# A change to a kernel

A Trainium2 kernel in raw Bass. Each change is traced through the code before it is run; then its result is given, and at the end why.

## The inputs

From the reference program:

~~~python
D_MODEL = 1024
BATCH = 1
SEQ = 256
DEPTH = 1
CHUNK = 64
HEAD_DIM = 64
N_HEADS_SB = 4
N_HEADS_CH = 8
CONV_CH = 256
CONV_WIDTH = 3
N_PREV_CHUNKS = 8
BAND = (N_PREV_CHUNKS + 1) * CHUNK
REL_CLIP = 128
Q_BLOCK = 128
D_SB = N_HEADS_SB * HEAD_DIM
D_CH = N_HEADS_CH * HEAD_DIM
D_MIX = D_SB + D_CH + CONV_CH
D_IN = 3 * D_SB + 3 * D_CH + 3 * CONV_CH
N_OUT_GROUPS = D_MIX // HEAD_DIM
D_FF = ((8 * D_MODEL // 3 + 255) // 256) * 256
EPS = 1e-6
GMLP_WIDTH = 768
GMLP_GROUPS = 4
GMLP_GROUP_DIM = GMLP_WIDTH // GMLP_GROUPS
GMLP_CHUNK = 128
HEADS_PER_GROUP = 4
DILATED_GROUPS = ((128, 1), (512, 4), (2048, 16))
N_ATTN_GROUPS = 3
N_ATTN_HEADS = N_ATTN_GROUPS * HEADS_PER_GROUP
ATTN_WIDTH = N_ATTN_HEADS * HEAD_DIM
ATTN_OUT_WIDTH = HEADS_PER_GROUP * HEAD_DIM
ATTN_BLOCK = 128
ROPE_THETA = 500000.0
ROT_DIM = HEAD_DIM // 4
N_BRANCHES = 2
IN_WIDTH = 2 * GMLP_WIDTH + 3 * ATTN_WIDTH + N_BRANCHES * D_MODEL
D_FF_2 = 2816
_drawn_inputs = setup_inputs
def setup_inputs(seed=0):
    out = dict(first_inputs(seed))
    for name, value in second_inputs(seed + 1).items():
        if name != "x":
            out[name + "_2"] = value
    return out
def setup_inputs(seed=0):
    import zlib
    import numpy as np
    out = dict(_drawn_inputs(seed))
    spreads = {}
    factors = {'q_norm_w': 4.219,
     'k_norm_w': 5.337,
     'out_norm_w': 3.388,
     'ffn_norm_w': 4.665,
     'mix_norm_g_2': 7.198,
     'gmlp_norm_g_2': 27.676,
     'ffn_norm_g_2': 16.537,
     'conv_b_2': 47.222,
     'final_norm_g_2': 8.111,
     'b_spatial_2': 3.419}
    for name, (base, spread) in spreads.items():
        noise = np.random.default_rng([zlib.crc32(name.encode()), seed]).standard_normal(out[name].shape)
        drawn = base * np.exp(spread * noise) if base else spread * noise
        out[name] = __import__('jax').numpy.asarray(drawn.astype(out[name].dtype))
    for name, factor in factors.items():
        out[name] = (out[name] * factor).astype(out[name].dtype)
    return out
~~~

## The kernel

This version passes the check below. Parts that the changes do not touch are left out, as marked.

~~~python
import concourse.bass as bass
from concourse import mybir
import numpy as np
F32 = mybir.dt.float32
F32R = mybir.dt.float32r
I32 = mybir.dt.int32
ALU = mybir.AluOpType
ACT = mybir.ActivationFunctionType
AX = mybir.AxisListType
D = 1024
FF = 2816
NF = FF // 128
KT = D // 128
EPS = 1e-6
BIG = 1.0e30
HOLD = 4
WARM = 9
LAST = 640
UNIT = 1024
XT = 264
GROUPS_1 = [(0, 512), (512, 256), (768, 512), (1280, 512), (1792, 512)]
# ... lines 22 to 27 stand in the diff
TWO_PI = 6.283185307179586
TP_HI = round(TWO_PI * 1024) / 1024
TP_LO = TWO_PI - TP_HI
PI_32 = 3.1415925
INV_FREQ = [1.0, 0.1939227432012558, 0.03760603070259094, 0.007292664609849453, 0.0014142135623842478,
            0.00027424818836152554, 5.3182957344688475e-05, 1.0313385246263351e-05]
TURNS = {8: -1.6105975943630455, 16: 2.3772461169130457, 24: -0.8939688666801969}
# ... lines 35 to 37 left out
def ffn_steps():
    steps = [("up", 0)]
    for f in range(NF):
        steps.append(("gu" if f >= 4 else "g", f))
        if 0 <= f - 3 < NF - HOLD:
            steps.append(("dn", f - 3))
    return steps + [("dn", f) for f in range(NF - HOLD, NF)]
def merge_steps():
    steps = [("gate", d) for d in range(GATES_AHEAD)]
    for d in range(KT):
        if d + GATES_AHEAD < KT:
            steps.append(("gate", d + GATES_AHEAD))
        steps.append(("br", d))
        if 0 <= d - HOLD:
            steps.append(("out", d - HOLD))
    return steps + [("out", d) for d in range(KT - HOLD, KT)]
def weight_units():
    units = []
    def tiles(name, c0):
        units.append([(name, k, c0, 128) for k in range(KT)])
    def groups(name, cols):
        for c0, w in cols:
            per = UNIT // w
            for k in range(0, KT, per):
                units.append([(name, k + i, c0, w) for i in range(per)])
    def ffn(gate, up, up0, down):
        for what, f in ffn_steps():
            if what == "up":
                groups(up, [(up0, 512)])
            elif what == "dn":
                units.append([(down, f, 0, D)])
            else:
                tiles(gate, f * 128)
                if what == "gu":
                    tiles(up, up0 + f * 128)
# ... lines 73 to 79 stand in the diff
    for c in range(6):
        tiles("w_in_2", c * 128)
    for what, d in merge_steps():
        if what == "gate":
            for b in range(2):
                tiles("w_in_2", GATE_COLS + b * D + d * 128)
        elif what == "br":
# ... lines 87 to 95 left out
    def done(self, *name):
        self.count += 1
        self.also(*name)
        return self.sem, 1
    def also(self, *name):
        assert not name or self.value.setdefault(name, self.count) == self.count, name
    def of(self, *name):
        return self.sem, self.value[name] if self.counted else 0
# ... lines 104 to 107 left out
        self.engine, self.had = engine, {}
    def wait_ge(self, sem, value):
        if self.had.get(sem.name, 0) < value:
            self.had[sem.name] = value
            self.engine.wait_ge(sem, value)
class Count:
    def then_inc(self, sem, value):
        return self
    def wait_ge(self, sem, value):
        return self
# ... lines 118 to 124 left out
def by64(ap):
    return ap.rearrange("p (g d) -> p g d", d=64)
def over64(ap):
    return ap.unsqueeze(2).broadcast_to([128, ap.shape[1], 64])
def half_cols(hf):
    return slice(hf * 512, hf * 512 + 512)
GROUP_1 = [0, 4, 6, 10, 14]
CONV = 18
OUT_1 = 24
# ... lines 134 to 153 left out
def two_block_program(nc, T, out):
# ... lines 155 to 179 left out
    xsq = at((M.lo + 511) // 512 * 512, "xsq", [128, KT, 256])
    xres = M("xres", [128, 2, D])
    xa_at = M.lo
    xa = M("xa", [128, KT, 2, 256], F32R)
    xa_h, xa_l = xa[:, :, 0, :], xa[:, :, 1, :]
    xb_at = M.lo
    xb = M("xb", [128, KT, 2, 256], F32R)
    xb_h, xb_l = xb[:, :, 0, :], xb[:, :, 1, :]
    first = at(xb_at, "first", [128, KT, XT + 512])
# ... lines 189 to 196 left out
    N = Arena(phase)
# ... lines 198 to 204 left out
    vb = N("vb", [128, 2, 512])
# ... lines 206 to 220 left out
    wk = [N(f"wk{i}", [128, 384]) for i in range(8)]
# ... lines 222 to 224 left out
    yt = [N(f"yt{i}", [128, 512]) for i in range(2)]
    sq = [N(f"sq{i}", [128, 512]) for i in range(2)]
# ... lines 227 to 236 left out
    rden = N("rden", [128, 16])
# ... lines 238 to 260 left out
    N = Arena(C.lo)
# ... lines 262 to 282 left out
    pb = [nc.alloc_psum_tensor(f"bank{i}", [128, 512], F32) for i in range(8)]
# ... lines 284 to 287 left out
    s_first = [semaphore(f"first{k}") for k in range(KT)]
# ... lines 289 to 334 left out
        for hf in range(2):
# ... lines 336 to 345 left out
    def tensor(e):
        w = Waits(e)
        def mm(o, l, r, start, stop):
            return e.matmul(o, l, r, start=start, stop=stop)
# ... lines 350 to 353 left out
        def tr(o, i):
            return e.transpose(o, i, ident[:, :])
# ... lines 356 to 377 left out
        for k in range(KT):
# ... lines 379 to 384 left out
            for t in range(2):
                mm(pb[t][:, :], xa_l[:, k, t * 128:t * 128 + 128], h, False, False)
            w.wait_ge(*dve.of("lo", u, i))
            for t in range(2):
                m = mm(pb[t][:, :], xa_h[:, k, t * 128:t * 128 + 128], l, False, k == KT - 1)
# ... lines 390 to 401 left out
        def sb_transposes():
            w.wait_ge(*dve.of("qk", 1))
            w.wait_ge(*pool.of("ident"))
            for half_, bank in ((0, 4), (1, 5)):
                for b in range(2):
                    for t in range(2):
                        c, i = b * 256 + t * 128, half_ * 256 + b * 128
                        m = tr(pb[bank][:, c:c + 128], qa[:, t, i:i + 128])
                m.then_inc(*pe.done("sbT", half_))
        def sb_scores(b):
            w.wait_ge(*act.of("sb qT"))
            w.wait_ge(*dve.of("sb kT"))
            for i in range(2):
# ... lines 415 to 417 left out
                mm(pb[bank][:, 0:256], k[:, 0:128], q, True, True)
                m = mm(pb[bank][:, 256:384], k[:, 128:256], q[:, 128:256], True, True)
                m.then_inc(*pe.done("sb score", 2 * b + i))
        def sb_after(b):
            for i in range(2):
# ... lines 423 to 426 left out
                mm(o[:, 0:384], tri_r[:, :], hi[:, :], True, False)
                mm(o[:, 128:256], negs_r[:, :], hi[:, 256:384], False, False)
                w.wait_ge(*dve.of("Ll", h))
                mm(o[:, 0:384], tri_r[:, :], lo[:, :], False, False)
                mm(o[:, 128:256], negs_r[:, :], lo[:, 256:384], False, True).then_inc(*pe.done("after", h))
        def sb_out(b):
            if b == 0:
                w.wait_ge(*act.of("rbc"))
            for k in range(2):
                for i in range(2):
                    h, gm = 2 * b + i, wk[4 * i + 3]
                    w.wait_ge(*act.of("weight", h))
                    o = pb[7][64 * i:64 * i + 64, 256 * b + 128 * k:256 * b + 256]
                    m = mm(o, va[:, k, h * 64:h * 64 + 64], gm[:, 256 * k:256 + 128 * k], k == 0, k == 1)
            m.then_inc(*pe.done("sb out", b))
        def spread_rows():
# ... lines 443 to 445 left out
            mm(pb[7][:, 0:256], negs_r[:, :], dgr_h[:, :], True, False)
            mm(pb[7][:, 0:256], negs_r[:, :], dgr_l[:, :], False, True).then_inc(*pe.done("rows"))
        def ch_transposes(src, n, freed):
            for hf in range(2):
                bank = 4 + hf
                w.wait_ge(*freed(hf))
                for b in range(2):
                    for t in range(2):
                        c, i = b * 256 + t * 128, (2 * hf + b) * 128
                        m = tr(pb[bank][:, c:c + 128], src[:, t, i:i + 128])
# ... lines 456 to 458 left out
        for t in range(2):
            m = mm(pb[7][:, t:t + 1], xsq[:, 0, t * 128:t * 128 + 128], ones[:, 0:1], True, True)
# ... lines 461 to 486 left out
        mm(pb[6][:, :], blk_r[:, :], sb_hl[0][:, :], True, False)
        mm(pb[6][:, :], blk_r[:, :], sb_hl[1][:, :], False, True).then_inc(*pe.done("sb sums"))
        w.wait_ge(*dve.of("head norm", 1, 1))
        ch_transposes(kb, 1, lambda hf: act.of("ch qT", hf))
# ... lines 491 to 495 left out
        def ch_score(h):
            b, p0, bank = h // 2, 64 * (h % 2), 4 + h % 2
            q, k = qtb[p0:p0 + 64, b, :], ktb[p0:p0 + 64, b, :]
            w.wait_ge(*dve.of("ch kT", b // 2))
            if h < 2:
                w.wait_ge(*dve.of("ch kT", h % 2))
            else:
                w.wait_ge(*dve.of("ch score", h - 2, 0))
            mm(pb[bank][:, 0:256], q[:, 128:256], k, True, True)
            mm(pb[bank][:, 256:384], q[:, 0:128], k[:, 0:128], True, True).then_inc(*pe.done("ch score", h))
        def ch_probs(h):
            bank, s = 6 + h % 2, wk[h % 4]
            w.wait_ge(*act.of("ch exp", h, 0))
            if h == 0:
                w.wait_ge(*act.of("sb ln"))
            elif h == 1:
# ... lines 512 to 527 stand in the diff
            for b in range(2):
                for t in range(2):
                    m = tr(pb[bank][:, b * 256 + t * 128:b * 256 + t * 128 + 128],
                           y[:, t * 256 + b * 128:t * 256 + b * 128 + 128])
            m.then_inc(*pe.done("ch yT", g))
        conv_unit(0)
        ch_score(0)
        ch_score(1)
        conv_unit(1)
        ch_probs(0)
        ch_probs(1)
        ch_score(2)
# ... lines 540 to 565 stand in the diff
                w.wait_ge(*(act.of("xn", s) if (t, hf) == (1, 0) else dve.of("norm", s, t, hf)))
                w.wait_ge(*freed(hf))
                for i in range(4):
                    c = hf * 512 + i * 128
                    m = tr(pb[bank][:, i * 128:i * 128 + 128], xn[:, c:c + 128])
                m.then_inc(*pe.done("nT", s, t, hf))
        def held_out(s, units, left, freed):
            for i, u in enumerate(units):
                w.wait_ge(*dve.of("lo", u))
                lh, ll, ready = left(i)
                w.wait_ge(*ready)
                for hf in range(2):
                    m = out_unit(u, 0, hf, lh, ll, False, i == HOLD - 1)
                    if i == HOLD - 1:
                        m.then_inc(*pe.done("acc", s, 0, hf))
            for i, u in enumerate(units):
                if i == HOLD - 1:
                    norm_transposes(s, 0, freed)
                lh, ll, ready = left(i)
                for hf in range(2):
                    m = out_unit(u, 1, hf, lh, ll, False, i == HOLD - 1)
                    if i == HOLD - 1:
                        m.then_inc(*pe.done("acc", s, 1, hf))
                if i == HOLD - 1:
                    pe.also("free", u)
                else:
                    m.then_inc(*pe.done("free", u))
        def mix_1(k):
            return xb_h[:, k, :], xb_l[:, k, :], dve.of("y", k)
# ... lines 595 to 601 stand in the diff
                    if k == 0:
                        w.wait_ge(*(act.of("ch pT", 6 + hf) if t else dve.of("ch score", 6 + hf, 0)))
# ... lines 604 to 618 stand in the diff
            for t in range(2):
                for i in range(4):
                    u = base + i
                    if t == 0 and i == 3:
                        norm_transposes(s_in, 1, lambda hf: dve.of("T", s_in, 0, hf))
                    w.wait_ge(*dve.of("lo", u))
# ... lines 625 to 630 left out
                    elif i == 3:
                        m.then_inc(*pe.done("up", n))
            for what, f, u in ffn_plan(base):
                bank = gate_bank(f)
                if what == "dn" and f < NF - HOLD:
# ... lines 636 to 643 left out
                elif what != "dn":
# ... lines 645 to 647 left out
                    elif f < 4:
                        w.wait_ge(*act.of("uf", n, f - 2))
                    elif f < 6:
# ... lines 651 to 654 left out
                    if f == 0:
                        for i in range(2):
                            w.wait_ge(*act.of("ux", n, 1))
                            for j in range(2):
                                for t in range(2):
                                    c = j * 256 + t * 128
                                    m = tr(pb[i][:, c:c + 128], g.ux[t][:, (2 * i + j) * 128:(2 * i + j) * 128 + 128])
# ... lines 662 to 666 left out
        def down(n):
            g = gated[n]
            return lambda i: (g.hh[(NF - HOLD + i) % 6], g.hl[(NF - HOLD + i) % 6], dve.of("hl", n, NF - HOLD + i))
        ffn(1, xa, FFN_1, 1, 2, lambda t: dve.of("conv", 5) if t else act.of("cv ln"))
        held_out(2, range(FFN_1 + 62, FFN_1 + 66), down(1),
                 lambda hf: dve.of("up", 1, NF - 2) if hf else dve.of("gate", 1, NF - 2))
        def group_2(i, n, ts=(0, 1)):
# ... lines 674 to 677 left out
            for t in ts:
# ... lines 679 to 681 left out
                elif n == 0:
# ... lines 683 to 688 left out
        def qk_transposes(src, what, i, bank, freed):
            w.wait_ge(*freed)
            for j in range(2):
                for t in range(2):
                    c = (2 * i + j) * 128
                    m = tr(pb[bank][:, j * 256 + t * 128:j * 256 + t * 128 + 128], src[:, t, c:c + 128])
            m.then_inc(*pe.done(what, i))
        def dl_scores(m):
# ... lines 697 to 700 left out
            for g in range(3):
                c = slice((0, 256, 384)[g], (256, 384, 512)[g])
                keys = slice(0, 256) if g == 0 else slice(t * 128, t * 128 + 128)
                for i in range(2):
                    r = slice(64 * i, 64 * i + 64)
                    if g == 0 and m > 0:
                        w.wait_ge(*dve.of("dl score", m - 1, i))
                    x = mm(pb[4 + 2 * i][:, c], qt[r, 2 * g + p, t * 128:t * 128 + 128], kt[r, 2 * g + p, keys], True, True)
                    if g == 2:
                        x.then_inc(*pe.done("dl score", m, i))
        def dl_probs(m):
            for i in range(2):
                bank = 5 + 2 * i
                w.wait_ge(*dve.of("dl prob", m, i))
                if m > 0:
                    w.wait_ge(*(dve.of("dl pT", m - 1, 1) if i else act.of("dl pT", m - 1, 0)))
                for b in range(4):
                    c = slice(b * 128, b * 128 + 128)
                    x = tr(pb[bank][:, c], sc[i][:, c])
                x.then_inc(*pe.done("dl T", m, i))
        def dl_out(m):
            p, t = DL[m]
            for b, (g, k) in enumerate(((0, 0), (0, 1), (1, t), (2, t))):
                for i in range(2):
                    w.wait_ge(*(dve.of("dl pT", m, 1) if i else act.of("dl pT", m, 0)))
                    c = (4 * g + 2 * p + i) * 64
                    x = mm(pb[3][64 * i:64 * i + 64, p * 256 + t * 128:p * 256 + t * 128 + 128], vtok[:, k, c:c + 64],
                           pt[i][:, b * 128:b * 128 + 128], b == 0, b == 3)
            x.then_inc(*pe.done("dl out", m))
        def token_mix_split(c):
            bank = 4 + c // 2
            w.wait_ge(*dve.of("dl score", 3, c // 4))
            for t in range(2):
                o = (c % 2) * 256 + t * 128
                for j in range(2):
                    c0 = c * 128 + 64 * j
                    mm(pb[bank][64 * j:64 * j + 64, o:o + 128], zv[:, t, c0:c0 + 64], ws[:, c0 // 192, :], True, True)
        def token_mix(i, cs):
            bank = 4 + i
            w.wait_ge(*(act.of("dl pT", 3, 0) if i == 1 else dve.of("dl score", 3, i // 2)))
            for c in cs:
                for t in range(2):
                    o = (c % 2) * 256 + t * 128
                    m = mm(pb[bank][:, o:o + 128], zv[:, t, c * 128:c * 128 + 128], ws[:, c * 128 // 192, :], True, True)
# ... lines 745 to 805 left out
        for what, d, u in merge_plan():
# ... lines 807 to 829 left out
            elif d < KT - HOLD:
                w.wait_ge(*dve.of("lo", u))
                w.wait_ge(*dve.of("m lo", d))
                for t in range(2):
                    for hf in range(2):
                        if d == 0:
                            w.wait_ge(*dve.of(*(("dl pT", 3, 1) if (t, hf) == (1, 1) else ("mixed", 2 * t + hf))))
# ... lines 837 to 842 left out
        for i in range(HOLD):
            u = FFN_2 + 62 + i
            w.wait_ge(*dve.of("lo", u))
            lh, ll, ready = left(i)
            w.wait_ge(*ready)
# ... lines 848 to 851 left out
        for n, (bank, c0, c1) in enumerate(((6, 0, 512), (7, 512, 768), (0, 768, 1024))):
            for i in range(HOLD):
                u = FFN_2 + 62 + i
                lh, ll, ready = left(i)
                if n == 2 and i == 0:
                    w.wait_ge(*dve.of("gate", 2, NF - 1))
                m = mm3(pb[bank][:, 0:c1 - c0], lh[:, 128:256], ll[:, 128:256], whi[u % NH][:, c0:c1], wlo[u % NH][:, c0:c1],
                        n == 2 and i == 0, i == HOLD - 1)
            m.then_inc(*pe.done("end", n))
    def scalar(e):
        w = Waits(e)
        ready = {"unit": 4}
        def op(o, i, f, **options):
            return e.activation(o, i, f, **options)
        def copy(o, i, **options):
            return e.activation(o, i, ACT.Copy, **options)
        def hi_to(n):
            for u in range(ready["unit"], min(n, NU - 1) + 1):
                w.wait_ge(*landed(u))
                if u >= NH:
                    w.wait_ge(*pe.of("free", u - NH))
                copy(whi[u % NH][:, :], raw_of(u)).then_inc(*act.done("hi", u))
                ready["unit"] = u + 1
        e.preload_act_table_set("natural_log_exp_and_others")
        for k in range(KT):
            u, i = k // 2, k % 2
            w.wait_ge(s_first[k], 16)
            copy(xa_h[:, k, :], first[:, k, 0:256], scale=first[:, k, 256:257]).then_inc(*act.done("xhi", k))
            copy(whi[u][:, half_cols(i)], first[:, k, XT:XT + 512]).then_inc(*act.done("hi", u, i))
# ... lines 881 to 884 left out
        def group_1(i, dst):
# ... lines 886 to 889 left out
            for t in range(2):
                scaled = {"scale": rstd[:, t:t + 1]} if i else {}
                copy(dst[:, t, 0:width], pb[2 * (i % 2) + t][:, 0:width], **scaled).then_inc(*act.done("group", i, t))
        def softplus(b):
            for i in range(2):
                zm, sp = wk[4 * i:4 * i + 2]
# ... lines 896 to 901 left out
        def rest_high(b):
            for i in range(2):
                w.wait_ge(*dve.of("g", 2 * b + i))
                copy(L_h[i][:, :], wk[4 * i + 2][:, :]).then_inc(*act.done("Lh", 2 * b + i))
        def weights(b):
            for i in range(2):
                gm = wk[4 * i + 3]
                w.wait_ge(*dve.of("after", 2 * b + i))
                op(gm[:, :], gm[:, :], ACT.Exp).then_inc(*act.done("weight", 2 * b + i))
        def head_squares(n, x):
            for t in range(2):
# ... lines 913 to 915 left out
                op(sq[t][:, :], x[:, t, :], ACT.Square, scale=0.125).then_inc(*act.done("head square", n, t))
# ... lines 917 to 921 left out
        copy(dgr_h[:, :], flat(dgr[:, :, :])).then_inc(*act.done("dgrh"))
        w.wait_ge(*pe.of("sbT", 0))
        copy(flat(qta[:, :, :]), pb[4][:, :], scale=0.125).then_inc(*act.done("sb qT"))
# ... lines 925 to 933 left out
        copy(rbc[:, :], pb[7][:, 0:256]).then_inc(*act.done("rbc"))
# ... lines 935 to 947 left out
        for hf in range(2):
            w.wait_ge(*pool.of("qkg"))
            w.wait_ge(*pe.of("chT", 0, hf))
            copy(flat(qtb[:, 2 * hf:2 * hf + 2, :]), pb[4 + hf][:, :], scale=qkg[:, 0:1]).then_inc(*act.done("ch qT", hf))
        w.wait_ge(*dve.of("head sum", 1, 0))
        w.wait_ge(*pe.of("sb out", 1))
        op(sq[0][:, :], pb[7][:, :], ACT.Square, scale=0.125).then_inc(*act.done())
        w.wait_ge(*act.now())
        copy(sb_hl[0][:, :], sq[0][:, :]).then_inc(*act.done("sb hi"))
        hi_to(22)
        group_1(4, vb)
# ... lines 959 to 961 left out
        op(sq[0][:, :], pb[6][:, :], ACT.Ln, bias=eps[:, 0:1]).then_inc(*act.done("sb ln"))
        w.wait_ge(*act.now())
        op(sq[0][:, :], sq[0][:, :], ACT.Exp, scale=-0.5).then_inc(*act.done("sb root"))
        def conv(n, o):
# ... lines 966 to 968 left out
            copy(o, pb[n % 2][:, 256:512]).then_inc(*act.done("conv", n))
        def ch_exp(h):
            s = wk[h % 4]
            for c, t in ((slice(0, 256), 1), (slice(256, 384), 0)):
                i = h // 4 * 8 + t * 4 + h % 4
                w.wait_ge(*dve.of("ch score", h, t))
                op(s[:, c], s[:, c], ACT.Exp, bias=nmx[:, i:i + 1], scale=-1.0,
                   accum_out=den[:, i:i + 1]).then_inc(*act.done("ch exp", h, t))
# ... lines 977 to 982 stand in the diff
        def ch_finish(g):
            w.wait_ge(*pe.of("ch yT", g))
            for b in range(2):
                k = 2 + 2 * g + b
                copy(xb_h[:, k, :], pb[2 + g][:, b * 256:b * 256 + 256],
                     scale=vec[:, V_ON + k:V_ON + k + 1]).then_inc(*act.done("y", k))
# ... lines 989 to 993 left out
        copy(xb_h[:, 0:2, :], yt[0][:, :].rearrange("p (k t) -> p k t", k=2)).then_inc(*act.done("y", 0))
# ... lines 995 to 1002 left out
        ch_probs(3)
        ch_exp(4)
        ch_exp(5)
        hi_to(26)
        conv(3, cvh[:, 1, :])
        ch_probs(4)
# ... lines 1009 to 1028 stand in the diff
        w.wait_ge(*act.now())
        op(cvf[:, :], cvf[:, :], ACT.Exp, scale=-0.5).then_inc(*act.done("cv root"))
        w.wait_ge(*dve.of("cv scaled", 1))
        copy(xb_h[:, 6:8, :], cvy[:, :, :]).then_inc(*act.done("y", 6))
        ch_finish(1)
        hi_to(OUT_1 + 8)
        def squares(s, t):
            for hf in range(2):
# ... lines 1037 to 1040 left out
                elif s > 1:
                    w.wait_ge(*pe.of("nT", s - 1, 1, hf))
                op(xn[:, c], xres[:, t, c], ACT.Square, scale=1.0 / 32,
                   accum_out=ss[:, 2 * t + hf:2 * t + hf + 1]).then_inc(*act.done("sq", s, t, hf))
        def transposed(s, t, dst):
            for hf in range(2):
                w.wait_ge(*pe.of("nT", s, t, hf))
                copy(dst[:, 4 * hf:4 * hf + 4, 0, t * 128:t * 128 + 128],
                     pb[2 + hf][:, :].rearrange("p (k t) -> p k t", k=4)).then_inc(*act.done("T", s, t, hf))
        def norm(s, u0, dst):
# ... lines 1051 to 1057 left out
            copy(xn[:, 0:512], xn[:, 0:512], scale=rstd[:, 1:2]).then_inc(*act.done("xn", s))
            transposed(s, 1, dst)
            hi_to(u0 + 10)
        norm(1, OUT_1 + 4, xa)
        def ffn(n, base):
            g = gated[n]
            def high(f):
# ... lines 1065 to 1067 left out
                copy(g.hh[f % 6][:, :], g.hx[f % 2][:, :]).then_inc(*act.done("hh", n, f))
# ... lines 1069 to 1086 left out
            copy(g.ux[0][:, :], pb[0][:, :]).then_inc(*act.done("ux", n, 0))
            hi_to(base + 8)
            w.wait_ge(*pe.of("free", base + 3))
            copy(g.ux[1][:, :], pb[1][:, :]).then_inc(*act.done("ux", n, 1))
            for what, f, u in ffn_plan(base):
                bank = gate_bank(f)
                if what == "dn":
                    if f < NF - HOLD:
# ... lines 1095 to 1106 left out
                elif what == "g":
# ... lines 1108 to 1112 left out
                if f == 0:
                    for i in range(2):
                        w.wait_ge(*pe.of("upT", n, i))
                        copy(flat(g.uf[:, 2 * i:2 * i + 2, :]), pb[i][:, :]).then_inc(*act.done("uf", n, i))
                w.wait_ge(*pe.of("free", u))
                copy(g.gr[f % 2][:, :], pb[bank][:, 256:512]).then_inc(*act.done("gate", n, f))
                if what == "gu":
# ... lines 1120 to 1124 left out
                    copy(g.hx[f % 2][:, :], pb[bank + 1][:, 256:512]).then_inc(*act.done("up", n, f))
# ... lines 1126 to 1128 left out
        def group_2(i, func, *parts):
            width = GROUPS_2[i][1]
            w.wait_ge(*pe.of("free", GROUP_2[i] + width // 128 - 1))
            for p, (dst, c0, c1, b0) in enumerate(parts):
# ... lines 1133 to 1141 left out
        def dl_probs(m):
# ... lines 1143 to 1145 left out
            copy(pt[0][:, :], pb[5][:, :]).then_inc(*act.done("dl pT", m, 0))
        def u_high(c):
            w.wait_ge(*pe.of("free", U_2 + c))
            w.wait_ge(*act.of("v square", 1))
            copy(uT[:, c, :], pb[(2, 0, 1, 0, 1, 2)[c]][:, 256:512]).then_inc(*act.done("u", c))
# ... lines 1151 to 1154 left out
        def token_high(i):
            w.wait_ge(*dve.of("token", i))
            copy(xa_h[:, 2 * i:2 * i + 2, :], yy[i][:, :].rearrange("p (k t) -> p k t", k=2)).then_inc(*act.done("token", i))
# ... lines 1158 to 1214 left out
        for what, d, u in merge_plan():
            if what == "gate":
                for b in range(2):
# ... lines 1218 to 1225 left out
                    copy(sg[d % 4][:, 256 * b:256 * b + 256], pb[b][:, 256:512]).then_inc(*act.done("gate sum", d, b))
                    if (d, b) == (0, 0):
                        token_high(1)
            elif what == "br":
# ... lines 1230 to 1233 left out
                for b in range(2):
                    if d:
                        w.wait_ge(*dve.of("m", d - 1))
                    copy(mt[:, 256 * b:256 * b + 256], pb[2 + b][:, 256:512]).then_inc(*act.done("branch", d, b))
# ... lines 1238 to 1240 left out
                copy(mh[d % 6][:, :], mx[d % 2][:, :]).then_inc(*act.done("mh", d))
# ... lines 1242 to 1246 left out
        for hf in range(2):
            c = half_cols(hf)
            w.wait_ge(*dve.of("res", 4, 0, hf))
            op(junk[:, c], xres[:, 0, c], ACT.Square, scale=1.0 / 32, accum_out=ss[:, hf:hf + 1]).then_inc(*act.done("sq", 4, 0, hf))
        w.wait_ge(*dve.of("end weighted", 0, 1))
        w.wait_ge(*pool.of("rstd", 4, 0))
        for hf in range(2):
            c = half_cols(hf)
            copy(xn[:, c], xn[:, c], scale=rstd[:, 0:1]).then_inc(*act.done("end", 0, hf))
        for n, c in ((0, slice(0, 512)), (1, slice(512, 768))):
            w.wait_ge(*dve.of("res", 4, 1, n))
            op(junk[:, c], xres[:, 1, c], ACT.Square, scale=1.0 / 32, accum_out=ss[:, 2 + n:3 + n]).then_inc(*act.done("sq", 4, 1, n))
        w.wait_ge(*dve.of("end weighted", 1, 2))
        w.wait_ge(*pool.of("rstd", 4, 1))
        copy(last[:, LAST:D], last[:, LAST:D], scale=rstd[:, 1:2]).then_inc(*act.done("end", 1, 1))
# ... lines 1262 to 1264 left out
    def vector(e):
        w = Waits(e)
        ready = {"unit": 4}
        def tt(o, a, b, op):
            return e.tensor_tensor(out=o, in0=a, in1=b, op=op)
# ... lines 1270 to 1296 left out
        for i in range(2):
            k = 4 * i
            w.wait_ge(*act.of("square", i))
            tt(xsq[:, k:k + 2, :], xsq[:, k:k + 2, :], xsq[:, k + 2:k + 4, :], ALU.add).then_inc(*dve.done())
            w.wait_ge(*dve.now())
            tt(xsq[:, k, :], xsq[:, k, :], xsq[:, k + 1, :], ALU.add).then_inc(*dve.done())
        w.wait_ge(*dve.now())
        tt(xsq[:, 0, :], xsq[:, 0, :], xsq[:, 4, :], ALU.add).then_inc(*dve.done("square sum"))
# ... lines 1305 to 1308 left out
        def masked(b):
            for i in range(2):
                w.wait_ge(*pool.of("sbmask"))
                w.wait_ge(*pe.of("sb score", 2 * b + i))
                tt(wk[4 * i][:, :], pb[4 + i][:, 0:384], flat(sbmask[:, :, :]), ALU.add).then_inc(*dve.done("zm", 2 * b + i))
        def logs(b):
            for i in range(2):
                zm, sp, L, gm = wk[4 * i:4 * i + 4]
# ... lines 1317 to 1319 left out
        def rest_low(b):
            for i in range(2):
                w.wait_ge(*act.of("Lh", 2 * b + i))
                low(L_l[i][:, :], wk[4 * i + 2][:, :], L_h[i][:, :]).then_inc(*dve.done("Ll", 2 * b + i))
        def after(b):
            for i in range(2):
                gm = wk[4 * i + 3]
                w.wait_ge(*dve.of("g", 2 * b + i))
                w.wait_ge(*pe.of("after", 2 * b + i))
                tt(gm[:, :], pb[4 + i][:, 0:384], gm[:, :], ALU.add).then_inc(*dve.done("after", 2 * b + i))
        def head_sums(n):
            for t in range(2):
                w.wait_ge(*act.of("head square", n, t))
                e.tensor_reduce(hst[:, n, 0, 8 * t:8 * t + 8], by64(sq[t][:, :]), AX.X,
                                ALU.add).then_inc(*dve.done("head sum", n, t))
        def head_scale(n, x):
            w.wait_ge(*pool.of("head root", n))
            for t in range(2):
                tt(by64(x[:, t, :]), by64(x[:, t, :]), over64(hst[:, n, 1, 8 * t:8 * t + 8]),
# ... lines 1339 to 1373 left out
        low(sb_hl[1][:, :], sq[0][:, :], sb_hl[0][:, :]).then_inc(*dve.done("sb lo"))
# ... lines 1375 to 1377 left out
        for hf in range(2):
            w.wait_ge(*pe.of("chT", 1, hf))
            e.tensor_copy(flat(ktb[:, 2 * hf:2 * hf + 2, :]), pb[4 + hf][:, :]).then_inc(*dve.done("ch kT", hf))
        lo_to(23)
        w.wait_ge(*act.of("sb root"))
        for b in range(2):
            c = slice(b * 256, b * 256 + 256)
            stt(yt[0][:, c], pb[7][:, c], vec[:, V_ON + b:V_ON + b + 1], sq[0][:, c], ALU.mult,
# ... lines 1386 to 1388 left out
        def ch_score(h):
            bank, s = 4 + h % 2, wk[h % 4]
            w.wait_ge(*pool.of("bias"))
            w.wait_ge(*pe.of("ch score", h))
            if h >= 4:
                w.wait_ge(*pe.of("ch T", h - 4))
            for c0, c1, m0, t in ((0, 256, 0, 1), (256, 384, 128, 0)):
                i = (h // 4) * 8 + t * 4 + h % 4
                e.tensor_tensor_reduce(s[:, c0:c1], pb[bank][:, c0:c1], bias[:, h, m0:256], -1.0, BIG, ALU.add, ALU.min,
                                       nmx[:, i:i + 1]).then_inc(*dve.done("ch score", h, t))
        def conv_taps(ft):
# ... lines 1400 to 1402 left out
            tt(h, h, cva[:, ft, :], ALU.mult).then_inc(*dve.done())
            w.wait_ge(*act.of("r2bc"))
            w.wait_ge(*dve.now())
            tt(h, h, r2bc[:, :], ALU.mult).then_inc(*dve.done())
# ... lines 1407 to 1411 left out
            stt(cvy[:, ft, 2:256], cvh[:, ft, 0:254], taps[0], cvy[:, ft, 2:256], ALU.mult, ALU.add).then_inc(*dve.done())
            w.wait_ge(*dve.now())
            tt(y, y, rbc[:, :], ALU.mult).then_inc(*dve.done("conv y", ft))
        def conv_gate(ft):
            w.wait_ge(*dve.of("conv", 4 + ft))
            tt(cvy[:, ft, :], cvh[:, ft, :], cvy[:, ft, :], ALU.mult).then_inc(*dve.done("cv out", ft))
# ... lines 1418 to 1426 stand in the diff
            e.tensor_reduce(st[:, g, 0:8], by64(sq[g][:, :]), AX.X, ALU.add).then_inc(*dve.done("ch sum", g))
        def ch_scale(g):
            w.wait_ge(*pool.of("ch root", g))
            w.wait_ge(*dve.of("ch y", g))
            tt(by64(yt[g][:, :]), by64(yt[g][:, :]), over64(st[:, g, 8:16]), ALU.mult).then_inc(*dve.done("ch scaled", g))
        def ch_finish(g):
# ... lines 1433 to 1442 left out
        low(xb_l[:, 0:2, :], yt[0][:, :].rearrange("p (k t) -> p k t", k=2), xb_h[:, 0:2, :]).then_inc(*dve.done("y", 0))
        dve.also("y", 1)
        conv(1, cvh[:, 0, :])
        ch_score(2)
        ch_score(3)
        conv_taps(0)
        lo_to(25)
        conv(2, cva[:, 1, :])
        ch_score(4)
# ... lines 1452 to 1482 stand in the diff
        ch_finish(1)
        lo_to(OUT_1 + 8)
        def residual(s, t):
            for hf in range(2):
                c = half_cols(hf)
                w.wait_ge(*pe.of("acc", s, t, hf))
                tt(xres[:, t, c], pb[4 + 2 * t + hf][:, :], xres[:, t, c], ALU.add).then_inc(*dve.done("res", s, t, hf))
# ... lines 1490 to 1492 left out
        def transposed(s, t, dst):
            for hf in range(2):
                k, o = slice(4 * hf, 4 * hf + 4), slice(t * 128, t * 128 + 128)
# ... lines 1496 to 1498 left out
        def norm(s, u0, slot, landed_rows, dst):
# ... lines 1500 to 1511 left out
            w.wait_ge(*act.of("sq", s, 1, 0))
            tt(xn[:, 0:512], xres[:, 1, 0:512], gain[:, 0:512], ALU.mult).then_inc(*dve.done("weighted", s))
# ... lines 1514 to 1517 left out
        norm(1, OUT_1 + 4, 0, 1, xa)
        def ffn(n, base):
# ... lines 1520 to 1528 left out
            def product(f):
                w.wait_ge(*act.of("uf", n, 1))
                w.wait_ge(*act.of("g", n, f))
                tt(g.hx[f % 2][:, :], g.uf[:, f, :], g.ga[f % 2][:, :], ALU.mult).then_inc(*dve.done("x", n, f))
# ... lines 1533 to 1537 left out
            for what, f, u in ffn_plan(base):
                bank = gate_bank(f)
                if what == "dn":
                    if f < NF - HOLD:
# ... lines 1542 to 1551 left out
                elif what == "g":
# ... lines 1553 to 1557 left out
                if what == "gu":
# ... lines 1559 to 1564 left out
                    tt(x, x, ga, ALU.mult).then_inc(*dve.done("x", n, f))
# ... lines 1566 to 1584 left out
        def dl_probs(m):
# ... lines 1586 to 1588 left out
            e.tensor_copy(pt[1][:, :], pb[7][:, :]).then_inc(*dve.done("dl pT", m, 1))
        def u_join(c):
            join(uT[:, c, :], (2, 0, 1, 0, 1, 2)[c], act.of("u", c)).then_inc(*dve.done("u", c))
        def token_read(i):
# ... lines 1593 to 1595 left out
            for c in (2 * i, 2 * i + 1):
                o = slice((c % 2) * 256, (c % 2) * 256 + 256)
# ... lines 1598 to 1600 left out
        def token_product(i):
            w.wait_ge(*act.of("gelu", i))
            w.wait_ge(*dve.of("mixed", i))
            tt(yy[i][:, :], yy[i][:, :], flat(uT[:, 2 * i:2 * i + 2, :]), ALU.mult).then_inc(*dve.done("token", i))
# ... lines 1605 to 1609 left out
        for i, bank in enumerate((7, 4, 5)):
# ... lines 1611 to 1651 left out
        for what, d, u in merge_plan():
# ... lines 1653 to 1661 left out
            elif what == "br":
# ... lines 1663 to 1668 left out
                tt(mt[:, :], mt[:, :], sg[d % 4][:, :], ALU.mult).then_inc(*dve.done())
                w.wait_ge(*dve.now())
                tt(x, mt[:, 0:256], mt[:, 256:512], ALU.add).then_inc(*dve.done("m", d))
# ... lines 1672 to 1681 left out
        for hf in range(2):
            c = half_cols(hf)
            w.wait_ge(*dve.of("res", 4, 0, hf))
            tt(xn[:, c], xres[:, 0, c], gain[:, c], ALU.mult).then_inc(*dve.done("end weighted", 0, hf))
        for n, (bank, c0, c1) in enumerate(((6, 0, 512), (7, 512, 768), (0, 768, 1024))):
            c, added = slice(c0, c1), slice(c0, D) if n == 1 else slice(c0, c1)
            w.wait_ge(*pe.of("end", n))
            tt(xres[:, 1, added], pb[bank][:, 0:added.stop - c0], xres[:, 1, added], ALU.add).then_inc(*dve.done("res", 4, 1, n))
# ... lines 1690 to 1694 left out
            tt(last[:, c], xres[:, 1, c], gain[:, c], ALU.mult).then_inc(*dve.done("end weighted", 1, n))
# ... lines 1696 to 1698 left out
    def gpsimd(e):
# ... lines 1700 to 1702 left out
        def tt(o, a, b, op):
            return e.tensor_tensor(out=o, in0=a, in1=b, op=op)
# ... lines 1705 to 1734 left out
        tt(qkg[:, :], vec[:, V_QK:V_QK + 1], vec[:, V_QK + 1:V_QK + 2], ALU.mult).then_inc(*pool.done())
# ... lines 1736 to 1746 left out
        for g in range(2):
            w.wait_ge(*dve.of("ch sum", g))
            ts(st[:, g, 0:8], st[:, g, 0:8], EPS, None, ALU.add).then_inc(*pool.done())
            w.wait_ge(*pool.now())
            inv_sqrt(st[:, g, 8:16], st[:, g, 0:8], 8).then_inc(*pool.done("ch root", g))
        def root(s, t):
            w.wait_ge(*act.of("sq", s, t, 1))
# ... lines 1754 to 1766 left out
        for i, step in ((2, 2.0), (3, 8.0)):
# ... lines 1768 to 1772 left out
            tt(rnd[:, :], rnd[:, :], dist[:, :], ALU.subtract).then_inc(*pool.done())
# ... lines 1774 to 1792 left out
        def plus(o, a, b, op=ALU.add):
            w.wait_ge(*pool.now())
            tt(o, a, b, op).then_inc(*pool.done())
# ... lines 1796 to 1838 left out
        def rotate(what, x, h0, h1, copied):
# ... lines 1840 to 1842 left out
            for t in range(2):
# ... lines 1844 to 1848 left out
                tt(m[0], x1, cos, ALU.mult).then_inc(*pool.done())
                tt(m[1], x2, sin, ALU.mult).then_inc(*pool.done())
                tt(m[2], x1, sin, ALU.mult).then_inc(*pool.done())
                tt(m[3], x2, cos, ALU.mult).then_inc(*pool.done())
                w.wait_ge(*pool.now())
                tt(x1, m[0], m[1], ALU.subtract).then_inc(*pool.done())
                tt(x2, m[2], m[3], ALU.add).then_inc(*pool.done(what, t))
# ... lines 1856 to 1865 left out
        w.wait_ge(*act.of("sq", 4, 1, 1))
# ... lines 1867 to 1940 left out
~~~

## The check

Each version is built for the chip and then run in the instruction-level simulator with its race detector on. The run must end, and the outputs must be finite and agree with the reference within bounds. A version can fail by a data race, a semaphore race, a deadlock, NaN or inf, wrong values, a read of memory that it has not written, or a refusal by the build. The simulator fills memory that was never written with NaN and refuses most reads of bytes that still belong to an earlier tile.

## Change 1, to the kernel above

~~~diff
--- before.py
+++ after.py
@@ -22,6 +22,7 @@
 CONV_COLS = [2560, 2816, 2688, 2944, 2304, 2432]
 GROUPS_2 = [(1536, 512), (2048, 512), (2560, 512), (3072, 512), (3584, 256), (768, 512), (1280, 256)]
 GATES_AHEAD = 2
+MIX_ORDER = [0, 1, 2, 3, 6, 7, 4, 5]
 GATE_COLS = 3840
 V_ON, V_QK, V_CW, V_GG, V_C2, V_CB, V_N = 0, 8, 10, 16, 22, 88, 110
 MAGIC = 1.5 * 2.0 ** 23
@@ -73,7 +74,7 @@
     groups("w_in", GROUPS_1)
     for c0 in CONV_COLS:
         tiles("w_in", c0)
-    for k in range(KT):
+    for k in MIX_ORDER:
         units.append([("w_out", k, 0, D)])
     ffn("w_gate", "w_up", 0, "w_down")
     groups("w_in_2", GROUPS_2)
@@ -512,16 +513,29 @@
                 w.wait_ge(*dve.of("sb scaled", 1))
             else:
                 w.wait_ge(*act.of("ch pT", h - 2))
-            for i in range(3):
-                m = tr(pb[bank][:, i * 128:i * 128 + 128], s[:, i * 128:i * 128 + 128])
+            for i, c in enumerate((256, 0, 128)):
+                m = tr(pb[bank][:, i * 128:i * 128 + 128], s[:, c:c + 128])
             m.then_inc(*pe.done("ch T", h))
-        def ch_out(h):
-            bank, p, c, o = 2 + h // 4, wk[4 + h % 4], slice(h * 64, h * 64 + 64), (h % 4) * 64
-            o0, o1 = pb[bank][:, o:o + 64], pb[bank][:, 256 + o:256 + o + 64]
-            w.wait_ge(*act.of("ch pT", h))
-            mm(o1, p[:, 0:128], vb[:, 0, c], True, False)
-            mm(o1, p[:, 128:256], vb[:, 1, c], False, True)
-            mm(o0, p[:, 256:384], vb[:, 0, c], True, True).then_inc(*pe.done("ch out", h))
+        def ch_out(n):
+            b = n % 2
+            if n >= 2:
+                w.wait_ge(*act.of("ch oT", n - 2))
+            for k in range(2):
+                for i in range(2):
+                    h = 2 * n + i
+                    w.wait_ge(*act.of("ch pT", h))
+                    o = pb[2][64 * i:64 * i + 64, 256 * b + 128 * k:256 * b + 256]
+                    m = mm(o, vb[:, k, h * 64:h * 64 + 64], wk[4 + h % 4][:, 256 * k:256 + 128 * k], k == 0, k == 1)
+            m.then_inc(*pe.done("ch out", n))
+        def ch_back(g):
+            w.wait_ge(*act.of("ch oT", 2 * g + 1))
+            if g:
+                w.wait_ge(*dve.of("ch y", 0))
+            for t in range(2):
+                for b in range(2):
+                    m = tr(pb[3][:, t * 256 + b * 128:t * 256 + b * 128 + 128],
+                           sq[g][:, b * 256 + t * 128:b * 256 + t * 128 + 128])
+            m.then_inc(*pe.done("ch back", g))
         def ch_finish(g):
             bank, y = 2 + g, yt[g]
             w.wait_ge(*dve.of("ch scaled", g))
@@ -540,26 +554,23 @@
         ch_score(3)
         conv_unit(2)
         ch_out(0)
-        ch_out(1)
         ch_probs(2)
         ch_probs(3)
         ch_score(4)
         ch_score(5)
         conv_unit(3)
-        ch_out(2)
-        ch_out(3)
+        ch_out(1)
         ch_probs(4)
         ch_probs(5)
         ch_score(6)
         ch_score(7)
         conv_unit(4)
-        ch_out(4)
-        ch_out(5)
+        ch_out(2)
         ch_probs(6)
         ch_probs(7)
+        ch_back(0)
         conv_unit(5)
-        ch_out(6)
-        ch_out(7)
+        ch_out(3)
         def norm_transposes(s, t, freed):
             for hf in range(2):
                 bank = 2 + hf
@@ -595,7 +606,7 @@
         for k in range(KT - HOLD):
             u = OUT_1 + k
             w.wait_ge(*dve.of("lo", u))
-            lh, ll, ready = mix_1(k)
+            lh, ll, ready = mix_1(MIX_ORDER[k])
             w.wait_ge(*ready)
             for t in range(2):
                 for hf in range(2):
@@ -604,15 +615,17 @@
                     m = out_unit(u, t, hf, lh, ll, k == 0, False)
             m.then_inc(*pe.done("free", u))
             if k == 0:
+                ch_back(1)
                 ch_finish(0)
             elif k == 1:
                 w.wait_ge(*dve.of("cv lo"))
                 w.wait_ge(*dve.of("conv", 4))
                 mm(pb[0][:, :], blk_r[:, :], cv_hl[0][:, :], True, False)
                 mm(pb[0][:, :], blk_r[:, :], cv_hl[1][:, :], False, True).then_inc(*pe.done("cv sums"))
-            elif k == 2:
+            elif k == 3:
                 ch_finish(1)
-        held_out(1, [OUT_1 + k for k in range(HOLD, KT)], lambda i: mix_1(HOLD + i), lambda hf: dve.of("y", 3 + 2 * hf))
+        held_out(1, [OUT_1 + k for k in range(HOLD, KT)], lambda i: mix_1(MIX_ORDER[HOLD + i]),
+                 lambda hf: dve.of("y", 3 + 2 * hf))
         def ffn(n, x, base, s_in, s_out, up_freed):
             g = gated[n]
             xh, xl = x[:, :, 0, :], x[:, :, 1, :]
@@ -977,6 +990,10 @@
         def ch_probs(h):
             w.wait_ge(*pe.of("ch T", h))
             copy(wk[4 + h % 4][:, :], pb[6 + h % 2][:, 0:384]).then_inc(*act.done("ch pT", h))
+        def ch_back(n):
+            c = slice(n % 2 * 256, n % 2 * 256 + 256)
+            w.wait_ge(*pe.of("ch out", n))
+            copy(sq[n // 2][:, c], pb[2][:, c]).then_inc(*act.done("ch oT", n))
         def ch_square(g):
             w.wait_ge(*dve.of("ch y", g))
             op(sq[g][:, :], yt[g][:, :], ACT.Square, scale=0.125).then_inc(*act.done("ch square", g))
@@ -1009,20 +1026,25 @@
         ch_probs(5)
         ch_exp(6)
         ch_exp(7)
+        ch_back(0)
+        ch_back(1)
         hi_to(27)
-        ch_square(0)
         conv(4, cvh[:, 0, :])
         ch_probs(6)
         ch_probs(7)
         hi_to(28)
+        ch_square(0)
         conv(5, cvh[:, 1, :])
+        ch_back(2)
+        ch_back(3)
         hi_to(29)
-        ch_square(1)
         w.wait_ge(*dve.of("cv out", 1))
         op(cvf[:, :], flat(cvy[:, :, :]), ACT.Square, scale=0.125).then_inc(*act.done())
         w.wait_ge(*act.now())
         copy(cv_hl[0][:, :], cvf[:, :]).then_inc(*act.done("cv hi"))
         ch_finish(0)
+        hi_to(30)
+        ch_square(1)
         hi_to(31)
         w.wait_ge(*pe.of("cv sums"))
         op(cvf[:, :], pb[0][:, :], ACT.Ln, bias=eps[:, 0:1]).then_inc(*act.done("cv ln"))
@@ -1418,9 +1440,9 @@
         def ch_divide(g):
             w.wait_ge(*act.of("ch exp", 4 * g + 3, 0))
             e.reciprocal(rden[:, g * 8:g * 8 + 8], den[:, g * 8:g * 8 + 8]).then_inc(*dve.done())
-            w.wait_ge(*pe.of("ch out", 4 * g + 3))
+            w.wait_ge(*pe.of("ch back", g))
             w.wait_ge(*dve.now())
-            tt(by64(yt[g][:, :]), by64(pb[2 + g][:, :]), over64(rden[:, 8 * g:8 * g + 8]),
+            tt(by64(yt[g][:, :]), by64(pb[3][:, :]), over64(rden[:, 8 * g:8 * g + 8]),
                ALU.mult).then_inc(*dve.done("ch y", g))
         def ch_sums(g):
             w.wait_ge(*act.of("ch square", g))
@@ -1452,31 +1474,31 @@
         ch_score(5)
         lo_to(26)
         conv(3, cvh[:, 1, :])
-        ch_divide(0)
         ch_score(6)
         ch_score(7)
         conv_taps(1)
         lo_to(27)
-        ch_sums(0)
+        ch_divide(0)
         conv(4, cvh[:, 0, :])
         conv_gate(0)
         lo_to(28)
+        ch_sums(0)
         conv(5, cvh[:, 1, :])
         conv_gate(1)
         ch_scale(0)
-        ch_divide(1)
         lo_to(29)
-        ch_sums(1)
         w.wait_ge(*act.of("cv hi"))
         low(cv_hl[1][:, :], cvf[:, :], cv_hl[0][:, :]).then_inc(*dve.done("cv lo"))
+        ch_divide(1)
         ch_finish(0)
         lo_to(30)
-        ch_scale(1)
+        ch_sums(1)
         lo_to(31)
         w.wait_ge(*act.of("cv root"))
         for b in range(2):
             stt(cvy[:, b, :], cvy[:, b, :], vec[:, V_ON + 6 + b:V_ON + 7 + b], cvf[:, b * 256:b * 256 + 256], ALU.mult,
                 ALU.mult).then_inc(*dve.done("cv scaled", b))
+        ch_scale(1)
         w.wait_ge(*act.of("y", 6))
         low(xb_l[:, 6:8, :], cvy[:, :, :], xb_h[:, 6:8, :]).then_inc(*dve.done("y", 6))
         dve.also("y", 7)
~~~

### Trace

1. Hunks in diff order.
 - `MIX_ORDER` is added, and the `w_out` units are reordered by it.
 - PE `ch_probs` transposes the score columns in order 256, 0, 128 into banks 6 and 7.
 - PE `ch_out(n)` now handles head pairs and writes halves of `pb[2]`. The new PE `ch_back(g)` transposes `sq[g]` into `pb[3]`.
 - The PE schedule changes, and the mix loop and `held_out` index through `MIX_ORDER`. `ch_finish(1)` moves to k == 3.
 - ACT gains `ch_back(n)`, copying a half of `pb[2]` into `sq[n // 2]`. Both squares move later.
 - DVE `ch_divide` reads `pb[3]` after "ch back". Divides, sums and scales move later.

2. Unit order. Unit `OUT_1 + k` holds rows `MIX_ORDER[k]`. For k = 0, 3 the left operands are 0 and 3; in `held_out`, i = 0 gives 6 and i = 3 gives 5. Each takes `mix_1(MIX_ORDER[...])`, so weights and operands match.

3. Probability layout. `ch_score` puts queries 128:256 against all keys in columns 0:256, and queries 0:128 against keys 0:128 in 256:384. After transposition, `wk` columns 0:128 are keys 0 by early queries, 128:256 keys 0 by late queries, and 256:384 keys 1 by late queries. In `ch_out`, k = 0 uses `wk[..][:, 0:256]` into 256 output columns; k = 1 uses 256:384 into the last 128. The causal product is right.

4. Do the start flags clear a live sum? For n = 0, i = 0 starts quadrants 0 and 1, and i = 1 starts quadrants 2 and 3. The k = 1 matmuls then add to columns already written. A start for n = 1 clears bits of the whole bank, but n = 0 has finished and its data stay. No partial sum is lost.

5. Layout back. Head 2n+i lies on partitions 64i, and `sq[g]` columns b*256+t*128 are transposed to `pb[3]` columns t*256+b*128. That gives head 4g+2b+i at t*256+(h%4)*64, matching `rden` index g*8+t*4+h%4. The values agree with the old form.

6. Reuse of `wk[4 + h % 4]`. ACT `ch_probs(4)` overwrites `wk[4]` after PE "ch T" 4, which follows `ch_out(0)` and `ch_out(1)` on PE. `ch_probs(6)` follows "ch T" 6, issued after `ch_out(2)`. The Trainium skill's tensor engine page states that matmuls complete in program order, so the reuse is ordered.

7. `sq` and `yt`. `ch_back(0)` writes `sq[0]` long after "sb scaled" 1, which PE `ch_probs(0)` awaits. `ch_square(g)` overwrites `sq[g]` after "ch y" g, which waits on PE "ch back" g. Both are closed.

8. Is there a cycle? PE `ch_out(2)` needs "ch oT" 0. ACT reaches it after `ch_exp(7)`, which depends on PE `ch_score(7)`, earlier on PE. PE `ch_back(0)` needs "ch oT" 1, next on ACT. ACT `ch_square(0)` follows `ch_probs(7)` and needs DVE "ch y" 0, hence PE `ch_back(0)`, which needs nothing later on ACT. PE `ch_back(1)` after k = 0 needs "ch oT" 3 and "ch y" 0. `ch_finish(1)` at k = 3 needs "ch scaled" 1, behind "cv root" and "cv sums" from k = 1. ACT `hi_to(30)` and `hi_to(31)` precede; `NH` is left out, but rows 0 to 3 can run before `ch_finish(1)`. No cycle appears.

9. Banks at the tail. `ch_finish(0)` writes `pb[2]` behind "ch oT" 3. `ch_back(1)` writes `pb[3]` behind "ch y" 0. `ch_finish(1)` writes `pb[3]` behind "ch scaled" 1, later than "ch y" 1. `norm_transposes` waits on "y" 3 and "y" 5, covering both readers. Closed.

10. Does PE touch `pb[2]` while ACT reads it? First, `ch_out(1)` has no wait, but ACT `ch_back(0)` follows `ch_exp(7)`, hence PE `ch_score(7)`, hence `ch_out(1)`. That pair is ordered.

11. Next pair: `ch_out(2)` writes `pb[2]` columns 0:256 with `w.wait_ge(*act.of("ch oT", n - 2))`, that is "ch oT" 0. ACT issues `ch_back(0)` then `ch_back(1)`, and the latter reads `pb[2]` columns 256:512 on all partitions. The other waits in `ch_out(2)` are "ch pT" 4 and 5, both issued before `ch_back(0)` on ACT. The printed lines of PE between `ch_score(7)` and `ch_out(2)` hold only `conv_unit(4)`, whose body is left out. Nothing printed puts the read of `ch_back(1)` before that write.

12. Same question for the last pair. `ch_out(3)` writes columns 256:512 after "ch oT" 1 and "ch pT" 6 and 7. ACT `ch_back(2)` waits only for "ch out" 2 and follows `conv(5)`, which reads the result of the unit PE finishes just before `ch_out(3)`. So `ch_back(2)` reads columns 0:256 while PE may be writing the other half, in the same quadrants. Nothing printed orders this pair in either direction.

13. The bytes are disjoint, but the bank is one. The Trainium skill's PSUM page says a TensorE write and a ScalarE read of one bank and quadrant at once raise `PSUM_COLLISION`, disjoint columns included, and that guarding must be by bank and quadrant. The half-bank wait of `n - 2` guards bytes only. `sb_out` also fills halves of `pb[7]`, but of its printed readers ACT's Square waits for "sb out" 1 and DVE's follows through "sb root", so no reader overlaps there.

14. Weighing. Layouts, reuse and ordering of queues hold. What remains is bank 2, written by PE and read by ACT with no order in two places; the second pair falls nearly together in time. The forecast is a PSUM bank conflict reported as a data race, with the doubt that the detector may judge by bytes or that the omitted bodies order the pair.

Verdict before the run: it fails with a data race (chance of passing: 36 in 100).

### Result

The version failed with a data race.

~~~text
PsumBankConflict: PSUM bank conflict (core 0): PE WRITE(bank2) and the earlier Activation READ(bank2) both use PSUM bank 2, partitions 0-31, and nothing orders them: the earlier instruction is Activation instruction #114 and engine PE is only synchronized with Activation instructions through #113.
Prior Instruction I-4620 : ACT Activation out=[dt.float32@sq0_122_set+256:[[512, 128], [1, 256]]] in=[dt.float32@bank2_set+256:[[512, 128], [1, 256]], 0, 1, 0] func=ActivationFunctionType.Copy  update:S[s_act]++1
Current Instruction I-998 :  PE Matmult wait:S[s_act]>=113 out=[dt.float32@bank2_set:[[512, 64], [1, 256]]] in=[dt.float32@wk4_109_set:[[384, 128], [1, 256]], dt.float32@vb_91_set+256:[[1024, 128], [1, 64]]] start_tensor_calc=True stop_tensor_calc=False tile_size=(128, 64) tile_position=(0, 0) 
~~~

## Trying a fix

Step 11 found this: I-998 is `ch_out(2)`, whose wait for 113 is "ch oT" 0, while Activation #114, I-4620, is `ch_back(1)` reading `bank2_set+256`. Waiting for "ch oT" `n - 1` orders it and also mends step 12's pair, `ch_out(3)` against `ch_back(2)`.

~~~diff
--- before.py
+++ after.py
@@ -520,5 +520,5 @@
             b = n % 2
             if n >= 2:
-                w.wait_ge(*act.of("ch oT", n - 2))
+                w.wait_ge(*act.of("ch oT", n - 1))
             for k in range(2):
                 for i in range(2):
~~~

`ch_out(2)` now follows `ch_back(1)`, and `ch_out(3)` follows `ch_back(2)`; `ch_out(1)` already precedes `ch_back(0)`. The risk is a cycle: `ch_back(2)` sits behind ACT `conv(5)` and `ch_square(0)`, which need only `conv_unit(5)` and PE `ch_back(0)`, both before `ch_out(3)`. The guard `n >= 2` stays, since a wait at n = 1 would deadlock. Left-out bodies, or a later fault that this one hid, are the remaining doubt. Chance of passing: 84 in 100.

The patched version passed the check.

The run confirms that waiting for the preceding copy cures the fault; the patched version was not run on a chip. It does not test the `ch_out(3)` pair alone. PE no longer fills one half of bank 2 while ACT copies the other. "need only" in the forecast is false: `ch_square(0)` waits for DVE "ch y" 0, behind `lo_to(27)`. What `conv(5)` needs was a guess at left-out lines. The printed code shows no other place to mend.

## Why change 1 failed

The rule that decides the case comes from the message, and the Trainium skill's PSUM page agrees: two engines are kept apart by bank × quadrant, not by bytes. Before the change each group of four heads had its own bank, and the only printed reader of its `ch_out` results, `ch_divide`, waited for "ch out" 4g+3. By the skill page a chip is harmed too when the two overlap: error 1004 and wrong read data; not run.

The trace in hindsight. The forecast was right, with the reported pair found in step 11. Step 1 is false in "scales move later" for one of the two: on DVE `ch_scale(0)` keeps its place after `conv_gate(1)`, and only `ch_scale(1)` moves; nothing rests on it. Step 7 is false in "which PE `ch_probs(0)` awaits": h == 0 waits "sb ln", and "sb scaled" 1 is awaited at h == 1; the ordering still holds through "ch pT" 1. Step 10 is false in "`ch_out(1)` has no wait": it waits "ch pT" 2 and 3. Step 11 leaned on `conv_unit(4)`, left out, and step 8 on the unprinted `NH`. The result settles the doubt whether the detector judges by bytes, and that `conv_unit(4)` does not order the pair. The second pair of step 12 was not reported; the patched version orders it, since `ch_out(3)` waits for "ch oT" 2, the increment of `ch_back(2)`.

To carry over. When a change splits one PSUM bank into halves used in turn by TensorE and a reader on another engine, check that each write is ordered, directly or through other waits, before or after every read of either half in the shared quadrants, not just of its own half.
